# A change to a kernel

A Trainium2 kernel in Tile. Each change is traced through the code before it is run; then its result is given, and at the end why.

## The inputs

From the reference program:

~~~python
D_MODEL = 2048
BATCH = 1
SEQ = 256
DEPTH = 4
N_MIXERS = 3
N_META = 16
GRID_W = 64
NA_WIN_ROWS = 8
NA_WIN_COLS = 16
Q_BLOCK = 128
A_HEADS = 16
A_HEAD_DIM = D_MODEL // A_HEADS
A_WIDTH = A_HEADS * A_HEAD_DIM
B_HEADS = 8
B_HEAD_DIM = D_MODEL // (2 * B_HEADS)
B_WIDTH = 2 * B_HEADS * B_HEAD_DIM
C_HEADS = 16
C_KV_HEADS = 4
C_HEAD_DIM = D_MODEL // C_HEADS
C_WIDTH = C_HEADS * C_HEAD_DIM
C_WINDOW = 128
N_A = (DEPTH + 2) // 3
N_B = (DEPTH + 1) // 3
N_C = DEPTH // 3
DEEPNORM_ALPHA = (2 * DEPTH) ** 0.25
DEEPNORM_BETA = (8 * DEPTH) ** -0.25
LN_EPS = 1e-5
RMS_EPS = 1e-5
NEG_INF = -1e30
kernel_name = 'hybrid_na_diff_swa_deepnorm_encoder'
F32 = jnp.float32
_drawn_inputs = setup_inputs
def setup_inputs(seed: int = 0) -> dict:
    key = jax.random.key(seed)
    ks = jax.random.split(key, 16)
    nrm = jax.random.normal
    d_in = D_MODEL ** -0.5
    x = nrm(ks[0], (BATCH, SEQ, D_MODEL), F32)
    meta_tokens = nrm(ks[1], (N_META, D_MODEL), F32)
    w_in_a = nrm(ks[2], (N_A, D_MODEL, 4 * A_WIDTH), F32) * d_in
    rpb_a = nrm(ks[3], (N_A, A_HEADS, 2 * NA_WIN_ROWS - 1, 2 * NA_WIN_COLS - 1), F32) * 0.1
    w_in_b = nrm(ks[4], (N_B, D_MODEL, 4 * B_WIDTH), F32) * d_in
    lam_q1_b = nrm(ks[5], (N_B, B_HEAD_DIM), F32) * 0.1
    lam_k1_b = nrm(ks[6], (N_B, B_HEAD_DIM), F32) * 0.1
    lam_q2_b = nrm(ks[7], (N_B, B_HEAD_DIM), F32) * 0.1
    lam_k2_b = nrm(ks[8], (N_B, B_HEAD_DIM), F32) * 0.1
    subln_g_b = 1.0 + 0.02 * nrm(ks[9], (N_B, 2 * B_HEAD_DIM), F32)
    w_in_c = nrm(ks[10], (N_C, D_MODEL, 2 * C_WIDTH + 2 * C_KV_HEADS * C_HEAD_DIM), F32) * d_in
    sink_c = nrm(ks[11], (N_C, C_HEADS), F32)
    w_out = nrm(ks[12], (DEPTH, D_MODEL, D_MODEL), F32) * (D_MODEL ** -0.5) * DEEPNORM_BETA
    ln_g = 1.0 + 0.02 * nrm(ks[13], (DEPTH, D_MODEL), F32)
    ln_b = 0.02 * nrm(ks[14], (DEPTH, D_MODEL), F32)
    return {'x': x, 'meta_tokens': meta_tokens, 'w_in_a': w_in_a, 'rpb_a': rpb_a,
            'w_in_b': w_in_b, 'lam_q1_b': lam_q1_b, 'lam_k1_b': lam_k1_b,
            'lam_q2_b': lam_q2_b, 'lam_k2_b': lam_k2_b, 'subln_g_b': subln_g_b,
            'w_in_c': w_in_c, 'sink_c': sink_c, 'w_out': w_out, 'ln_g': ln_g, 'ln_b': ln_b}
def setup_inputs(seed=0):
    import zlib
    import numpy as np
    out = dict(_drawn_inputs(seed))
    spreads = {}
    factors = {'rpb_a': 8.0,
     'lam_q1_b': 6.143,
     'lam_k1_b': 3.459,
     'lam_q2_b': 4.277,
     'lam_k2_b': 8.0,
     'subln_g_b': 8.0,
     'sink_c': 8.0}
    for name, (base, spread) in spreads.items():
        noise = np.random.default_rng([zlib.crc32(name.encode()), seed]).standard_normal(out[name].shape)
        drawn = base * np.exp(spread * noise) if base else spread * noise
        out[name] = jnp.asarray(drawn.astype(out[name].dtype))
    for name, factor in factors.items():
        out[name] = (out[name] * factor).astype(out[name].dtype)
    return out
~~~

## The kernel

This version passes the check below. Parts that the changes do not touch are left out, as marked.

~~~python
import math
from contextlib import ExitStack
import numpy as np
import concourse.bass as bass
import concourse.tile as tile
from concourse import mybir
from concourse._compat import with_exitstack
from concourse.masks import make_identity
F32 = mybir.dt.float32
F32R = mybir.dt.float32r
AF = mybir.ActivationFunctionType
ALU = mybir.AluOpType
AX = mybir.AxisListType
D = 2048
KT = D // 128
SEQ = 256
META = 16
NTOK = SEQ + META
GRID_W = 64
ROWS = SEQ // GRID_W
DEPTH = 4
KINDS = ("A", "B", "C", "A")
NKEY = 176
ALPHA = (2 * DEPTH) ** 0.25
QSCALE = 128.0 ** -0.5
LAMBDA_INIT = 0.8 - 0.6 * math.exp(-0.3 * 1)
GRAN = 4
CHUNK = 4
LOOKAHEAD = 9
DEFER = 4
BUFS = {"raw": 3, "wh": LOOKAHEAD + 1, "wl": LOOKAHEAD + 1, "qh": 2, "ql": 2, "kh": 2, "kl": 2,
        "vs": 2, "ez": 1, "gate": 3, "bias": 2, "s": 3, "s2": 2, "nm": 4, "sm": 4, "nm2": 4, "sm2": 4,
        "ph": 1, "pl": 1, "pmh": 1, "pml": 1, "ht": 3, "r": 4, "gb": 2, "vh": 2, "vl": 2, "vmh": 2, "vml": 2, "mt": 2,
        "os": 2, "sq": 2, "y": 1}
BANKS = {"acc": 3, "sc": 2, "tr": 2, "o": 1}
POS = np.array(
# ... lines 37 to 40 left out
REAL = POS[POS >= 0]
def in_tiles(kind):
    t = []
    if kind == "A":
        for h in range(16):
            t += [(("q", h), h), (("k", h), 16 + h), (("v", h), 32 + h), (("z", h), 48 + h)]
    elif kind == "B":
        for h in range(8):
            t += [(("q", 2 * h), 2 * h), (("k", 2 * h), 16 + 2 * h),
                  (("q", 2 * h + 1), 2 * h + 1), (("k", 2 * h + 1), 16 + 2 * h + 1),
                  (("v", 2 * h), 32 + 2 * h), (("v", 2 * h + 1), 32 + 2 * h + 1),
                  (("z", 2 * h), 48 + 2 * h), (("z", 2 * h + 1), 48 + 2 * h + 1)]
    else:
        for g in range(4):
            h = 4 * g
            t += [(("k", g), 16 + g), (("v", g), 20 + g)]
            order = [("q", h), ("q", h + 1), ("z", h), ("q", h + 2), ("z", h + 1),
                     ("q", h + 3), ("z", h + 2), ("z", h + 3)]
            t += [((n, i), i if n == "q" else 24 + i) for n, i in order]
    return t
def granules(layer):
    out = []
    t = in_tiles(KINDS[layer])
    if layer == 0:
        for k0 in range(0, KT, GRAN):
            out += [("in", e, k0, key) for key, e in t[:3]]
        t = t[3:]
    else:
        for key, e in t[:2]:
            out += [("in", e, k0, key) for k0 in range(0, KT - GRAN, GRAN)]
        out += [("in", e, KT - GRAN, key) for key, e in t[:2]]
        t = t[2:]
    for key, e in t:
        out += [("in", e, k0, key) for k0 in range(0, KT, GRAN)]
    for m in range(3):
        out += [("out", m, k0, ("o", m)) for k0 in range(0, KT - GRAN, GRAN)]
    out += [("out", m, KT - GRAN, ("o", m)) for m in range(3)]
    for m in range(3, KT):
        out += [("out", m, k0, ("o", m)) for k0 in range(0, KT, GRAN)]
    return out
def whole(t):
    return t.rearrange("p a b -> p (a b)")[:, :NTOK]
def grid(t):
    return t[:, :, 0:128]
def wide(t):
    return t.rearrange("p a b -> p (a b)")[:, :NTOK + 2]
class Emit:
    def __init__(self, ctx, tc, wts, xT, bias_a, dist_b, dist_c, lam_in, subln, sink, lnp, out):
        self.nc = nc = tc.nc
        self.tc = tc
        self.wts, self.bias_a, self.out = wts, bias_a, out
        self.sb = ctx.enter_context(tc.tile_pool(name="sb", bufs=1))
        self.ps = ctx.enter_context(tc.tile_pool(name="ps", bufs=1, space=bass.MemoryType.PSUM))
        self.n = 0
        self.tasks = []
        self.slot = 0
        self.ready = {}
        self.raw = []
        self.split = []
        self.seq = []
        self.inputs = (xT, dist_b, dist_c, lam_in, subln, sink, lnp)
    def st(self, shape, dt, tag):
        self.n += 1
        return self.sb.tile(shape, dt, tag=tag, name=f"{tag}_{self.n}", bufs=BUFS.get(tag, 1))
    def pt(self, tag):
        self.n += 1
        return self.ps.tile([128, 512], F32, tag=tag, name=f"{tag}_{self.n}", bufs=BANKS[tag])
    def tok(self, dt, tag):
        return self.st([128, 2, 144], dt, tag)
    def ptok(self, tag):
        return self.pt(tag)[:, :288].rearrange("p (a b) -> p a b", b=144)
    def mm3(self, out, lh, ll, rh, rl, start=True, stop=True):
        mm = self.nc.tensor.matmul
        mm(out, lhsT=lh, rhs=rh, start=start, stop=False)
        mm(out, lhsT=lh, rhs=rl, start=False, stop=False)
        mm(out, lhsT=ll, rhs=rh, start=False, stop=stop)
    def hilo(self, src, hi, lo, scale=None):
        nc = self.nc
        if scale is None:
            nc.scalar.copy(out=hi, in_=src)
            nc.vector.tensor_sub(out=lo, in0=src, in1=hi.bitcast(F32))
        else:
            nc.scalar.activation(hi, src, AF.Copy, scale=scale)
            nc.vector.scalar_tensor_tensor(out=lo, in0=src, scalar=scale, in1=hi.bitcast(F32),
                                           op0=ALU.mult, op1=ALU.subtract)
    def need(self, key, lag):
        while key not in self.ready or self.slot < self.ready[key][0] + lag:
            yield
        return self.ready[key][1]
    def done(self, key, val=None):
        self.ready[key] = (self.slot, val)
    def step(self):
        self.slot += 1
        live = []
        for t in self.tasks:
            try:
                next(t)
                live.append(t)
            except StopIteration:
                pass
        self.tasks = live
    def drain(self, key):
        n = 0
        while key not in self.ready:
            self.step()
            n += 1
            assert n < 1000, key
    def load_chunk(self, c):
        raw = self.st([128, CHUNK, GRAN, 128], F32, "raw")
        src = self.wts[c].rearrange("p (g k c) -> p g k c", g=CHUNK, k=GRAN)
        if c < 3:
            for g in range(CHUNK):
                self.nc.sync.dma_start(out=raw[:, g], in_=src[:, g])
        else:
            self.nc.sync.dma_start(out=raw, in_=src)
        self.raw.append(raw)
    def split_to(self, n):
        n = min(n, len(self.seq))
        while len(self.split) < n:
            i = len(self.split)
            while len(self.raw) <= i // CHUNK:
                self.load_chunk(len(self.raw))
            src = self.raw[i // CHUNK][:, i % CHUNK]
            wh = self.st([128, GRAN, 128], F32R, "wh")
            wl = self.st([128, GRAN, 128], F32R, "wl")
            self.hilo(src, wh, wl)
            self.split.append((wh, wl))
            if i % CHUNK == 0:
                while len(self.raw) < min(i // CHUNK + 3, self.wts.shape[0]):
                    self.load_chunk(len(self.raw))
    def setup(self, nlayers):
        nc = self.nc
        xT, dist_b, dist_c, lam_in, subln, sink, lnp = self.inputs
        nc.scalar.preload_act_table_set("natural_log_exp_and_others")
        self.seq = [(l,) + g for l in range(nlayers) for g in granules(l)]
        self.hset, self.yset = "h", "y"
        self.hh, self.hl, self.d, self.hres, self.uh, self.ul = ([None] * KT for _ in range(6))
        x = [self.tok(F32, f"yh{k}") for k in range(KT)]
        for kc in range(KT // GRAN):
            for k in range(kc * GRAN, kc * GRAN + GRAN):
                nc.sync.dma_start(out=whole(x[k]), in_=xT[k])
            if kc < 3:
                self.load_chunk(kc)
        for kc in range(KT // GRAN):
            for k in range(kc * GRAN, kc * GRAN + GRAN):
                self.hh[k], self.hl[k] = self.tok(F32R, f"hh{k}"), self.tok(F32R, f"hl{k}")
                self.hilo(whole(x[k]), whole(self.hh[k]), whole(self.hl[k]))
            self.split_to(min(3 * (kc + 1), LOOKAHEAD))
        self.ident = self.st([128, 128], F32, "ident")
        make_identity(nc, self.ident)
        self.ones = self.st([128, 128], F32, "ones")
        nc.gpsimd.memset(self.ones, 1.0)
        self.zero = self.st([META, NTOK], F32, "zero")
        nc.gpsimd.memset(self.zero, 0.0)
        self.lnp = self.st([128, DEPTH, KT, 2], F32, "lnp")
        nc.gpsimd.dma_start(out=self.lnp, in_=lnp)
        self.lnh, self.lnl = (self.st([128, DEPTH, KT, 2], F32R, n) for n in ("lnh", "lnl"))
        self.hilo(self.lnp, self.lnh, self.lnl)
        self.dist_in = {"B": dist_b, "C": dist_c}
        lam4 = self.st([128, 4], F32, "lam4")
        nc.gpsimd.dma_start(out=lam4, in_=lam_in)
        self.gcol = self.st([128, 2], F32, "gcol")
        nc.gpsimd.dma_start(out=self.gcol, in_=subln)
        self.sinkn = self.st([128, 16], F32, "sinkn")
        nc.gpsimd.dma_start(out=self.sinkn, in_=sink)
        nc.gpsimd.tensor_scalar_mul(self.gcol, self.gcol, 1.0 - LAMBDA_INIT)
        nc.gpsimd.tensor_scalar_mul(self.sinkn, self.sinkn, -1.0)
        self.lam4 = lam4
    def lam_task(self):
# ... lines 210 to 216 left out
        p = self.pt("tr")
        nc.tensor.matmul(p[:, :2], lhsT=self.ones, rhs=prod, start=True, stop=True)
        yield
        e = self.st([128, 2], F32, "lame")
        nc.scalar.activation(e, p[:, :2], AF.Exp)
        self.nlam = self.st([128, 1], F32, "nlam")
        nc.vector.tensor_sub(self.nlam, e[:, 1:2], e[:, 0:1])
        nc.vector.tensor_scalar_add(self.nlam, self.nlam, -LAMBDA_INIT)
    def evac_split(self, key, acc, scale, view):
        n = key[0]
        hi, lo = self.tok(F32R, n + "h"), self.tok(F32R, n + "l")
        self.hilo(view(acc), view(hi), view(lo), scale)
        f = lambda t: t.rearrange("p a b -> p (a b)")
        self.done(key, (f(hi), f(lo)))
    def evac_gate(self, key, acc, view):
        nc = self.nc
        ez, zc = self.tok(F32, "ez"), self.tok(F32, "gate")
        nc.scalar.activation(view(ez), view(acc), AF.Exp, scale=-1.0)
        nc.scalar.copy(out=view(zc), in_=view(acc))
        nc.gpsimd.tensor_scalar_add(view(ez), view(ez), 1.0)
        yield
        nc.vector.reciprocal(view(ez), view(ez))
        nc.gpsimd.tensor_tensor(out=view(zc), in0=view(zc), in1=view(ez), op=ALU.mult)
        self.done(key, zc)
    def finish(self, k, y, view):
        nc = self.nc
        yh, yl = self.tok(F32R, f"{self.yset}h{k}"), self.tok(F32R, f"{self.yset}l{k}")
        nc.scalar.copy(out=view(yh), in_=view(y))
        nc.gpsimd.tensor_tensor(out=view(yl), in0=view(y), in1=view(yh).bitcast(F32), op=ALU.subtract)
        self.yh[k], self.yl[k] = yh, yl
        self.done(("y", k))
    def on_in(self, kind, key, acc, last):
        n, i = key
        view = grid if last and n in "qz" else whole
        if n == "q":
            self.evac_split(key, acc, QSCALE, view)
            if kind == "A":
                self.tasks.append(self.attn_a(i, last))
            elif kind == "B" and i % 2 == 0:
                self.tasks.append(self.attn_b(i // 2))
            elif kind == "C":
                self.tasks.append(self.attn_c(i))
        elif n == "k":
            self.evac_split(key, acc, None, view)
        elif n == "v":
            vs = self.tok(F32, "vs")
            self.nc.scalar.copy(out=whole(vs), in_=whole(acc))
            self.done(key, whole(vs))
            if kind == "C":
                self.tasks.append(self.vt_c(i))
        else:
            yield from self.evac_gate(key, acc, view)
    def attn_a(self, h, last):
        nc, ident = self.nc, self.ident
        bias = self.st([128, 2, NKEY], F32, "bias")
        nc.sync.dma_start(out=bias, in_=self.bias_a[self.layer // 3, h])
        qh, ql = yield from self.need(("q", h), 2)
        kh, kl = yield from self.need(("k", h), 2)
        sc = self.pt("sc")
        for t in range(2):
# ... lines 277 to 310 left out
        ph, pl = self.st([88, 512], F32R, "ph"), self.st([88, 512], F32R, "pl")
        self.hilo(tr[:88, :], ph, pl)
        vs = yield from self.need(("v", h), 2)
# ... lines 314 to 321 left out
        vh, vl = self.st([88, 512], F32R, "vh"), self.st([88, 512], F32R, "vl")
# ... lines 323 to 336 left out
        yield
        view = grid if last else whole
        y = self.tok(F32, "y")
        nc.vector.tensor_mul(view(y), view(o), view(gate))
        self.finish(h, y, view)
    def attn_b(self, h):
        nc, ident = self.nc, self.ident
        bias = self.st([128, 2, NTOK], F32, "bias")
        nc.gpsimd.tensor_scalar_mul(bias, self.dist, -(2.0 ** (-8.0 * (h + 1) / 8)))
        tiles = ((0, 128, slice(0, 128)), (1, 128, slice(144, 272)), (2, META, slice(128, 144)))
        e, sums = [], []
        for j in range(2):
            qh, ql = yield from self.need(("q", 2 * h + j), 2)
            kh, kl = yield from self.need(("k", 2 * h + j), 2)
            s = self.st([128, 2, NTOK], F32, "s")
            s2 = self.st([META, NTOK], F32, "s2")
            nm, sm = self.st([128, 2], F32, "nm"), self.st([128, 2], F32, "sm")
            nm2, sm2 = self.st([META, 1], F32, "nm2"), self.st([META, 1], F32, "sm2")
            for t, rows, qs in tiles:
                sc = self.pt("sc")
                self.mm3(sc[:rows, :NTOK], qh[:, qs], ql[:, qs], kh[:, :NTOK], kl[:, :NTOK])
                yield
                dst = s[:, t] if t < 2 else s2
                b = bias[:, t] if t < 2 else self.zero
                m_ = nm[:, t:t + 1] if t < 2 else nm2
                a_ = sm[:, t:t + 1] if t < 2 else sm2
                nc.vector.tensor_tensor_reduce(out=dst, in0=sc[:rows, :NTOK], in1=b, scale=-1.0, scalar=3.0e38,
                                               op0=ALU.add, op1=ALU.min, accum_out=m_)
                nc.scalar.activation(dst, dst, AF.Exp, bias=m_, scale=-1.0, accum_out=a_)
            yield
            nc.vector.reciprocal(sm, sm)
# ... lines 368 to 386 left out
        for c, (rows, ks) in enumerate(keys):
# ... lines 388 to 391 left out
        vh, vl = self.st([128, 512], F32R, "vh"), self.st([128, 512], F32R, "vl")
# ... lines 393 to 396 left out
        for c, (rows, ks) in enumerate(keys):
# ... lines 398 to 427 left out
        rs = yield from self.rsqrt(ss[:, :NTOK], 1.0 / 256)
        for i in range(2):
# ... lines 430 to 435 left out
            self.finish(2 * h + i, y, whole)
    def rsqrt(self, src, scale, view=None):
        nc = self.nc
        x, y, t = (whole(self.tok(F32, "rs" + c)) for c in "xyt")
        nc.scalar.activation(y, src, AF.Ln, bias=1e-5, scale=scale)
        nc.scalar.activation(y, y, AF.Exp, scale=-0.5)
        nc.vector.tensor_scalar(out=x, in0=src, scalar1=scale, scalar2=1e-5, op0=ALU.mult, op1=ALU.add)
        nc.vector.scalar_tensor_tensor(out=t, in0=y, scalar=-0.5, in1=y, op0=ALU.mult, op1=ALU.mult)
        nc.vector.tensor_mul(t, t, x)
        nc.vector.scalar_tensor_tensor(out=y, in0=t, scalar=1.5, in1=y, op0=ALU.add, op1=ALU.mult)
        return y
        yield
    def vt_c(self, g):
        nc = self.nc
        vs = yield from self.need(("v", g), 2)
        tr, tr2 = self.pt("tr"), self.pt("tr")
        nc.tensor.transpose(tr[:, 0:128], vs[:, 0:128], self.ident)
        nc.tensor.transpose(tr[:, 128:256], vs[:, 144:272], self.ident)
        nc.tensor.transpose(tr2[:META, 0:128], vs[:, 128:144], self.ident)
        yield
        vh, vl = self.st([128, 256], F32R, "vh"), self.st([128, 256], F32R, "vl")
        wh, wl = self.st([META, 128], F32R, "vmh"), self.st([META, 128], F32R, "vml")
        self.hilo(tr[:, :256], vh, vl)
        self.hilo(tr2[:META, :128], wh, wl)
        self.done(("vt", g), (vh, vl, wh, wl))
    def attn_c(self, h):
        nc, ident = self.nc, self.ident
        g = h // 4
        bias = self.st([128, 2, NTOK], F32, "bias")
        nc.gpsimd.tensor_scalar_mul(bias, self.dist, -(2.0 ** (-8.0 * (h + 1) / 16)))
        s = self.st([128, 2, NTOK + 1], F32, "s")
        s2 = self.st([META, META + 1], F32, "s2")
        nc.gpsimd.tensor_copy(s[:, 0, NTOK:], self.sinkn[:, h:h + 1])
        nc.gpsimd.tensor_copy(s[:, 1, NTOK:], self.sinkn[:, h:h + 1])
        nc.gpsimd.tensor_copy(s2[:, META:], self.sinkn[:META, h:h + 1])
        nm, sm = self.st([128, 2], F32, "nm"), self.st([128, 2], F32, "sm")
        nm2, sm2 = self.st([META, 1], F32, "nm2"), self.st([META, 1], F32, "sm2")
        qh, ql = yield from self.need(("q", h), 2)
        kh, kl = yield from self.need(("k", g), 2)
        ms = slice(128, 144)
# ... lines 476 to 492 left out
        nc.scalar.activation(s2, s2, AF.Exp, bias=nm2, scale=-1.0, accum_out=sm2)
# ... lines 494 to 508 left out
        ph, pl = self.st([128, 2, 2, 128], F32R, "ph"), self.st([128, 2, 2, 128], F32R, "pl")
# ... lines 510 to 512 left out
        vh, vl, wh, wl = yield from self.need(("vt", g), 2)
# ... lines 514 to 516 left out
        self.mm3(whole(o), wh, wl, mh, ml, start=True, stop=False)
        for c in range(2):
            cs = slice(c * 128, (c + 1) * 128)
            self.mm3(grid(o), vh[:, cs], vl[:, cs], ph[:, c], pl[:, c], start=False, stop=(c == 1))
        gate = yield from self.need(("z", h), 0)
        yield
        y = self.tok(F32, "y")
        nc.vector.tensor_mul(whole(y), whole(o), whole(gate))
        self.finish(h, y, whole)
    def residual(self, m, view):
        self.hres[m] = self.tok(F32, "ht")
        self.nc.gpsimd.tensor_tensor(out=view(self.hres[m]), in0=view(self.hh[m]).bitcast(F32),
                                     in1=view(self.hl[m]).bitcast(F32), op=ALU.add)
    def on_out(self, l, hset, m, acc, view, last):
        nc = self.nc
        self.d[m] = self.tok(F32, f"{hset}l{m}" if last else "r")
        r = view(self.d[m])
        nc.vector.scalar_tensor_tensor(out=r, in0=view(self.hres[m]), scalar=ALPHA, in1=view(acc),
                                       op0=ALU.mult, op1=ALU.add)
        if m < 4:
            if m == 0:
                self.s1, self.s2 = self.tok(F32, "os"), self.tok(F32, "os")
                return
            a = view(self.d[0]) if m == 1 else view(self.s1)
            nc.gpsimd.tensor_tensor(out=view(self.s1), in0=a, in1=r, op=ALU.add)
            if m < 3:
                return
            yield
            yield
            yield
            pp = self.ptok("sc")
            nc.tensor.matmul(view(pp), lhsT=self.ones, rhs=view(self.s1), start=True, stop=True)
            yield
            self.piv = self.tok(F32, "ez")
            nc.scalar.activation(view(self.piv), view(pp), AF.Copy, scale=1.0 / 512)
            for i in range(4):
                self.accum(l, hset, i, view, last)
                yield
            return
        while ("d", l, m - 1) not in self.ready:
            yield
        self.accum(l, hset, m, view, last)
        if m == KT - 1:
            yield from self.norm_stats(l, view)
            if not last:
                yield from self.norm_all(l)
    def accum(self, l, hset, m, view, last):
        nc = self.nc
        d = view(self.d[m])
        eng = nc.gpsimd if m < 4 else nc.vector
        eng.tensor_tensor(out=d, in0=d, in1=view(self.piv), op=ALU.subtract)
        if not last:
            g = self.lnp[:, l, m, 0:1]
            uh, ul = self.tok(F32R, f"{hset}h{m}"), self.tok(F32R, f"{hset}l{m}")
            nc.scalar.activation(whole(uh), d, AF.Copy, scale=g)
            nc.vector.scalar_tensor_tensor(out=whole(ul), in0=d, scalar=g, in1=whole(uh).bitcast(F32),
                                           op0=ALU.mult, op1=ALU.subtract)
            for u, c in ((uh, self.lnh), (ul, self.lnl)):
                nc.gpsimd.tensor_copy(out=wide(u)[:, NTOK:], in_=c[:, l, m].bitcast(F32))
            self.uh[m], self.ul[m] = uh, ul
        sq = view(self.s2) if m == 0 else view(self.tok(F32, "sq"))
        nc.scalar.activation(sq, d, AF.Square)
        if m == 0:
            nc.gpsimd.tensor_copy(view(self.s1), d)
        elif m < KT - 1:
            nc.gpsimd.tensor_tensor(out=view(self.s1), in0=view(self.s1), in1=d, op=ALU.add)
            nc.gpsimd.tensor_tensor(out=view(self.s2), in0=view(self.s2), in1=sq, op=ALU.add)
        self.lastsq = sq
        self.done(("d", l, m))
    def norm_stats(self, l, view):
        nc = self.nc
        s1, s2, d, sq = view(self.s1), view(self.s2), view(self.d[KT - 1]), self.lastsq
        yield
        p1, p2 = self.ptok("sc"), self.ptok("sc")
        nc.tensor.matmul(view(p1), lhsT=self.ones, rhs=s1, start=True, stop=False)
        nc.tensor.matmul(view(p2), lhsT=self.ones, rhs=s2, start=True, stop=False)
        yield
        nc.tensor.matmul(view(p1), lhsT=self.ones, rhs=d, start=False, stop=True)
        nc.tensor.matmul(view(p2), lhsT=self.ones, rhs=sq, start=False, stop=True)
        yield
        negmu = s1
        nc.vector.tensor_scalar_mul(negmu, view(p1), -1.0 / D)
        x, y, t = (view(self.tok(F32, "rs" + c)) for c in "xyt")
        nc.scalar.activation(t, negmu, AF.Square)
        nc.vector.scalar_tensor_tensor(out=x, in0=view(p2), scalar=1.0 / D, in1=t, op0=ALU.mult, op1=ALU.subtract)
        nc.scalar.activation(y, x, AF.Ln, bias=1e-5)
        nc.scalar.activation(y, y, AF.Exp, scale=-0.5)
        nc.vector.scalar_tensor_tensor(out=t, in0=y, scalar=-0.5, in1=y, op0=ALU.mult, op1=ALU.mult)
        nc.vector.scalar_tensor_tensor(out=t, in0=x, scalar=1e-5, in1=t, op0=ALU.add, op1=ALU.mult)
        nc.vector.scalar_tensor_tensor(out=y, in0=t, scalar=1.5, in1=y, op0=ALU.add, op1=ALU.mult)
        self.done(("stats", l), (negmu, y))
    def norm_all(self, l):
        nc = self.nc
        negmu, rstd = self.ready[("stats", l)][1]
        uh, ul = self.uh, self.ul
        t = [None] * KT
        def load(k):
            t[k] = whole(self.tok(F32, "r"))
            nc.gpsimd.tensor_tensor(out=t[k], in0=whole(uh[k]).bitcast(F32), in1=whole(ul[k]).bitcast(F32), op=ALU.add)
        for k in range(4):
            load(k)
        for k in range(KT):
            g, b = self.lnp[:, l, k, 0:1], self.lnp[:, l, k, 1:2]
            nc.vector.scalar_tensor_tensor(out=t[k], in0=negmu, scalar=g, in1=t[k], op0=ALU.mult, op1=ALU.add)
            (nc.gpsimd if k % 2 else nc.vector).tensor_tensor(out=t[k], in0=t[k], in1=rstd, op=ALU.mult)
            hh, hl = self.tok(F32R, f"{self.hset}h{k}"), self.tok(F32R, f"{self.hset}l{k}")
            nc.scalar.activation(whole(hh), t[k], AF.Identity, bias=b)
            nc.vector.scalar_tensor_tensor(out=whole(hl), in0=t[k], scalar=b, in1=whole(hh).bitcast(F32),
                                           op0=ALU.add, op1=ALU.subtract)
            self.hh[k], self.hl[k] = hh, hl
            self.done(("h", l, k))
            if k + 4 < KT:
                load(k + 4)
            if k % 2:
                yield
    def norm_last(self, l, k):
        nc = self.nc
        negmu, rstd = self.ready[("stats", l)][1]
        h = grid(self.d[k])
        g, b = self.lnp[:, l, k, 0:1], self.lnp[:, l, k, 1:2]
        eng = nc.gpsimd if k % 3 == 1 else nc.vector
        eng.tensor_tensor(out=h, in0=h, in1=negmu, op=ALU.add)
        eng.tensor_tensor(out=h, in0=h, in1=rstd, op=ALU.mult)
        nc.scalar.activation(h, h, AF.Identity, bias=b, scale=g)
        nc.sync.dma_start(out=self.out[k].rearrange("p (a b) -> p a b", a=2), in_=h)
    def normed(self, l, kind, key, acc, last):
        nc = self.nc
        negmu, rstd = yield from self.need(("stats", l - 1), 0)
        a = wide(acc)
        gb = self.st([128, 2], F32, "gb")
        nc.vector.tensor_copy(out=gb, in_=a[:, NTOK:])
        p = self.tok(F32, "ht")
        t = whole(p)
        nc.vector.scalar_tensor_tensor(out=t, in0=negmu, scalar=gb[:, 0:1], in1=a[:, :NTOK], op0=ALU.mult, op1=ALU.add)
        nc.vector.tensor_mul(t, t, rstd)
        nc.vector.tensor_scalar_add(t, t, gb[:, 1:2])
        yield from self.on_in(kind, key, p, last)
    def run(self, nlayers):
        nc = self.nc
        self.setup(nlayers)
        self.tasks.append(self.lam_task())
        gi = 0
        for l in range(nlayers):
            kind, last = KINDS[l], l == nlayers - 1
            self.layer = l
            if l:
                self.hset, self.yset = self.yset, self.hset
            for n in [n for n in self.ready if n[0] in "qkvzy" or n[0] == "vt"]:
                del self.ready[n]
            self.yh, self.yl = [None] * KT, [None] * KT
            accs = {}
            if kind in self.dist_in:
                self.dist = self.st([128, 2, NTOK], F32, "dist")
                nc.gpsimd.dma_start(out=self.dist, in_=self.dist_in[kind])
            early = {key for key, _ in in_tiles(kind)[:DEFER]} if l else set()
            gridded = last and kind == "A"
            for which, e, k0, key in granules(l):
                self.step()
                self.split_to(gi + LOOKAHEAD)
                ks = range(k0, k0 + GRAN)
                if key in early:
                    for k in ks:
                        self.drain(("d", l - 1, k))
                    sh, sl, view = self.uh, self.ul, wide
                elif which == "in":
                    for k in ks if l else ():
                        self.drain(("h", l - 1, k))
                    sh, sl = self.hh, self.hl
                    view = grid if gridded and key[0] in "qz" else whole
                else:
                    for k in ks:
                        self.drain(("y", k))
                    sh, sl = self.yh, self.yl
                    view = grid if last else whole
                    if k0 == 0:
                        self.residual(e, view)
                if key not in accs:
                    accs[key] = self.ptok("acc")
                acc = view(accs[key])
                wh, wl = self.split[gi]
                self.split[gi] = None
                for j, k in enumerate(ks):
                    self.mm3(acc, wh[:, j], wl[:, j], view(sh[k]), view(sl[k]),
                             start=(k == 0), stop=(k == KT - 1))
                gi += 1
                if k0 + GRAN == KT:
                    a = accs.pop(key)
                    if key in early:
                        self.tasks.append(self.normed(l, kind, key, a, gridded))
                    elif which == "in":
                        self.tasks.append(self.on_in(kind, key, a, gridded))
                    else:
                        self.tasks.append(self.on_out(l, self.hset, e, a, view, last))
        self.drain(("stats", nlayers - 1))
        for k in range(KT):
            self.norm_last(nlayers - 1, k)
@with_exitstack
def hybrid_encoder(ctx, tc, nlayers, *args):
    with tc.manual_schedule():
        Emit(ctx, tc, *args).run(nlayers)
def weight_chunks(mats, nlayers):
    views = [[m.reshape(KT, 128, -1, 128) for m in p] for p in mats]
    seq = [(l,) + g for l in range(nlayers) for g in granules(l)]
    out = np.empty((len(seq) // CHUNK, 128, CHUNK, GRAN, 128), np.float32)
    for i, (l, which, e, k0, _) in enumerate(seq):
        out[i // CHUNK, :, i % CHUNK] = views[l][which == "out"][k0:k0 + GRAN, :, e].transpose(1, 0, 2)
    return out.reshape(len(out), 128, -1)
def window_bias(rpb):
    keypos = POS
    tiles = []
# ... lines 727 to 738 left out
def distances(window):
    d = np.zeros((128, 2, NTOK), np.float32)
    for t in range(2):
        q = POS[144 * t:144 * t + 128]
        dist = np.abs(q[:, None] - POS[None]).astype(np.float32)
        if window:
            dist[dist > window] = 1e33
        d[:, t] = np.where(POS[None] < 0, 0.0, dist)
    return d
def kernel(x, meta_tokens, w_in_a, rpb_a, w_in_b, lam_q1_b, lam_k1_b, lam_q2_b, lam_k2_b,
# ... lines 749 to 757 left out
    lnp = np.stack([a(ln_g), a(ln_b)], 1).reshape(DEPTH, 2, KT, 128).transpose(3, 0, 2, 1)
# ... lines 759 to 771 left out
    args = [nc.dram_tensor(n, v.shape, mybir.dt.from_np(v.dtype), kind="ExternalInput").ap()
            for n, v in arrays.items()]
    args.append(nc.dram_tensor("out_h", (KT, 128, SEQ), F32, kind="ExternalOutput").ap())
# ... lines 775 to 782 left out
~~~

## The check

Each version is built for the chip and then run in the instruction-level simulator with its race detector on. The run must end, and the outputs must be finite and agree with the reference within bounds. A version can fail by a data race, a semaphore race, a deadlock, NaN or inf, wrong values, a read of memory that it has not written, or a refusal by the build. The simulator fills memory that was never written with NaN and refuses most reads of bytes that still belong to an earlier tile. Tile gives a tile its slot at its first write; tiles of one tag take their slots in the order in which the code first writes them, while other ready work may be reordered; a deadlock over slots is found when the kernel is built.

## Change 1, to the kernel above

~~~diff
--- before.py
+++ after.py
@@ -26,11 +26,10 @@
 LAMBDA_INIT = 0.8 - 0.6 * math.exp(-0.3 * 1)
 GRAN = 4
 CHUNK = 4
-LOOKAHEAD = 9
-DEFER = 4
+LOOKAHEAD = 8
 BUFS = {"raw": 3, "wh": LOOKAHEAD + 1, "wl": LOOKAHEAD + 1, "qh": 2, "ql": 2, "kh": 2, "kl": 2,
         "vs": 2, "ez": 1, "gate": 3, "bias": 2, "s": 3, "s2": 2, "nm": 4, "sm": 4, "nm2": 4, "sm2": 4,
-        "ph": 1, "pl": 1, "pmh": 1, "pml": 1, "ht": 3, "r": 4, "gb": 2, "vh": 2, "vl": 2, "vmh": 2, "vml": 2, "mt": 2,
+        "ph": 1, "pl": 1, "pmh": 1, "pml": 1, "ht": 4, "r": 4, "gb": 2, "vh": 2, "vl": 2, "vmh": 2, "vml": 2, "mt": 2,
         "os": 2, "sq": 2, "y": 1}
 BANKS = {"acc": 3, "sc": 2, "tr": 2, "o": 1}
 POS = np.array(
@@ -84,6 +83,8 @@
     return t[:, :, 0:128]
 def wide(t):
     return t.rearrange("p a b -> p (a b)")[:, :NTOK + 2]
+def grid_wide(t):
+    return t[:, :, 0:130]
 class Emit:
     def __init__(self, ctx, tc, wts, xT, bias_a, dist_b, dist_c, lam_in, subln, sink, lnp, out):
         self.nc = nc = tc.nc
@@ -173,8 +174,7 @@
         xT, dist_b, dist_c, lam_in, subln, sink, lnp = self.inputs
         nc.scalar.preload_act_table_set("natural_log_exp_and_others")
         self.seq = [(l,) + g for l in range(nlayers) for g in granules(l)]
-        self.hset, self.yset = "h", "y"
-        self.hh, self.hl, self.d, self.hres, self.uh, self.ul = ([None] * KT for _ in range(6))
+        self.uh, self.ul, self.d, self.hres, self.pre = ([None] * KT for _ in range(5))
         x = [self.tok(F32, f"yh{k}") for k in range(KT)]
         for kc in range(KT // GRAN):
             for k in range(kc * GRAN, kc * GRAN + GRAN):
@@ -183,19 +183,21 @@
                 self.load_chunk(kc)
         for kc in range(KT // GRAN):
             for k in range(kc * GRAN, kc * GRAN + GRAN):
-                self.hh[k], self.hl[k] = self.tok(F32R, f"hh{k}"), self.tok(F32R, f"hl{k}")
-                self.hilo(whole(x[k]), whole(self.hh[k]), whole(self.hl[k]))
+                self.uh[k], self.ul[k] = self.tok(F32R, f"hh{k}"), self.tok(F32R, f"hl{k}")
+                self.hilo(whole(x[k]), whole(self.uh[k]), whole(self.ul[k]))
             self.split_to(min(3 * (kc + 1), LOOKAHEAD))
         self.ident = self.st([128, 128], F32, "ident")
         make_identity(nc, self.ident)
         self.ones = self.st([128, 128], F32, "ones")
         nc.gpsimd.memset(self.ones, 1.0)
-        self.zero = self.st([META, NTOK], F32, "zero")
+        self.zero = self.st([META, META], F32, "zero")
         nc.gpsimd.memset(self.zero, 0.0)
         self.lnp = self.st([128, DEPTH, KT, 2], F32, "lnp")
         nc.gpsimd.dma_start(out=self.lnp, in_=lnp)
         self.lnh, self.lnl = (self.st([128, DEPTH, KT, 2], F32R, n) for n in ("lnh", "lnl"))
         self.hilo(self.lnp, self.lnh, self.lnl)
+        self.lnab = self.st([128, DEPTH, KT], F32, "lnab")
+        nc.gpsimd.tensor_scalar_mul(self.lnab, self.lnp[:, :, :, 1], ALPHA)
         self.dist_in = {"B": dist_b, "C": dist_c}
         lam4 = self.st([128, 4], F32, "lam4")
         nc.gpsimd.dma_start(out=lam4, in_=lam_in)
@@ -222,50 +224,79 @@
         self.nlam = self.st([128, 1], F32, "nlam")
         nc.vector.tensor_sub(self.nlam, e[:, 1:2], e[:, 0:1])
         nc.vector.tensor_scalar_add(self.nlam, self.nlam, -LAMBDA_INIT)
-    def evac_split(self, key, acc, scale, view):
+    def rows(self, acc, view, l, scale=None):
+        nc = self.nc
+        if l == 0:
+            return view(acc), None
+        negmu, rstd, rstd_q = yield from self.need(("stats", l - 1), 0)
+        gb = self.st([128, 2], F32, "gb")
+        nc.vector.tensor_copy(out=gb, in_=wide(acc)[:, NTOK:])
+        t = self.tok(F32, "ht")
+        nc.vector.scalar_tensor_tensor(out=view(t), in0=view(negmu), scalar=gb[:, 0:1], in1=view(acc),
+                                       op0=ALU.mult, op1=ALU.add)
+        if scale:
+            nc.gpsimd.tensor_scalar_mul(gb[:, 1:2], gb[:, 1:2], scale)
+        nc.gpsimd.tensor_tensor(out=view(t), in0=view(t), in1=view(rstd_q if scale else rstd), op=ALU.mult)
+        yield
+        return view(t), gb[:, 1:2]
+    def add_col(self, out, x, b):
+        if b is None:
+            self.nc.scalar.copy(out=out, in_=x)
+        else:
+            self.nc.scalar.activation(out, x, AF.Identity, bias=b)
+    def evac_split(self, key, acc, scale, view, l):
         n = key[0]
+        x, b = yield from self.rows(acc, view, l, scale)
         hi, lo = self.tok(F32R, n + "h"), self.tok(F32R, n + "l")
-        self.hilo(view(acc), view(hi), view(lo), scale)
+        if b is None:
+            self.hilo(x, view(hi), view(lo), scale)
+        else:
+            self.add_col(view(hi), x, b)
+            self.nc.vector.scalar_tensor_tensor(out=view(lo), in0=x, scalar=b, in1=view(hi).bitcast(F32),
+                                                op0=ALU.add, op1=ALU.subtract)
         f = lambda t: t.rearrange("p a b -> p (a b)")
         self.done(key, (f(hi), f(lo)))
-    def evac_gate(self, key, acc, view):
-        nc = self.nc
+    def evac_gate(self, key, acc, view, l):
+        nc = self.nc
+        x, b = yield from self.rows(acc, view, l)
         ez, zc = self.tok(F32, "ez"), self.tok(F32, "gate")
-        nc.scalar.activation(view(ez), view(acc), AF.Exp, scale=-1.0)
-        nc.scalar.copy(out=view(zc), in_=view(acc))
-        nc.gpsimd.tensor_scalar_add(view(ez), view(ez), 1.0)
+        self.add_col(view(zc), x, b)
+        nc.scalar.activation(view(ez), view(zc), AF.Exp, scale=-1.0)
+        nc.gpsimd.tensor_scalar(out=view(ez), in0=view(ez), scalar1=1.0, scalar2=1.0, op0=ALU.mult, op1=ALU.add)
         yield
         nc.vector.reciprocal(view(ez), view(ez))
         nc.gpsimd.tensor_tensor(out=view(zc), in0=view(zc), in1=view(ez), op=ALU.mult)
         self.done(key, zc)
     def finish(self, k, y, view):
         nc = self.nc
-        yh, yl = self.tok(F32R, f"{self.yset}h{k}"), self.tok(F32R, f"{self.yset}l{k}")
+        yh, yl = self.tok(F32R, f"yh{k}"), self.tok(F32R, f"yl{k}")
         nc.scalar.copy(out=view(yh), in_=view(y))
         nc.gpsimd.tensor_tensor(out=view(yl), in0=view(y), in1=view(yh).bitcast(F32), op=ALU.subtract)
         self.yh[k], self.yl[k] = yh, yl
         self.done(("y", k))
-    def on_in(self, kind, key, acc, last):
+    def on_in(self, l, key, acc, last):
         n, i = key
+        kind = KINDS[l]
         view = grid if last and n in "qz" else whole
         if n == "q":
-            self.evac_split(key, acc, QSCALE, view)
             if kind == "A":
                 self.tasks.append(self.attn_a(i, last))
             elif kind == "B" and i % 2 == 0:
                 self.tasks.append(self.attn_b(i // 2))
             elif kind == "C":
                 self.tasks.append(self.attn_c(i))
+            yield from self.evac_split(key, acc, QSCALE, view, l)
         elif n == "k":
-            self.evac_split(key, acc, None, view)
+            yield from self.evac_split(key, acc, None, view, l)
         elif n == "v":
-            vs = self.tok(F32, "vs")
-            self.nc.scalar.copy(out=whole(vs), in_=whole(acc))
-            self.done(key, whole(vs))
             if kind == "C":
                 self.tasks.append(self.vt_c(i))
+            x, b = yield from self.rows(acc, view, l)
+            vs = self.tok(F32, "vs")
+            self.add_col(whole(vs), x, b)
+            self.done(key, whole(vs))
         else:
-            yield from self.evac_gate(key, acc, view)
+            yield from self.evac_gate(key, acc, view, l)
     def attn_a(self, h, last):
         nc, ident = self.nc, self.ident
         bias = self.st([128, 2, NKEY], F32, "bias")
@@ -342,7 +373,7 @@
     def attn_b(self, h):
         nc, ident = self.nc, self.ident
         bias = self.st([128, 2, NTOK], F32, "bias")
-        nc.gpsimd.tensor_scalar_mul(bias, self.dist, -(2.0 ** (-8.0 * (h + 1) / 8)))
+        nc.gpsimd.tensor_scalar(out=bias, in0=self.dist, scalar1=-(2.0 ** (-8.0 * (h + 1) / 8)), scalar2=0.0, op0=ALU.mult, op1=ALU.add)
         tiles = ((0, 128, slice(0, 128)), (1, 128, slice(144, 272)), (2, META, slice(128, 144)))
         e, sums = [], []
         for j in range(2):
@@ -357,7 +388,7 @@
                 self.mm3(sc[:rows, :NTOK], qh[:, qs], ql[:, qs], kh[:, :NTOK], kl[:, :NTOK])
                 yield
                 dst = s[:, t] if t < 2 else s2
-                b = bias[:, t] if t < 2 else self.zero
+                b = bias[:, t] if t < 2 else self.zero[:, 0:1].to_broadcast([META, NTOK])
                 m_ = nm[:, t:t + 1] if t < 2 else nm2
                 a_ = sm[:, t:t + 1] if t < 2 else sm2
                 nc.vector.tensor_tensor_reduce(out=dst, in0=sc[:rows, :NTOK], in1=b, scale=-1.0, scalar=3.0e38,
@@ -462,7 +493,7 @@
         nc, ident = self.nc, self.ident
         g = h // 4
         bias = self.st([128, 2, NTOK], F32, "bias")
-        nc.gpsimd.tensor_scalar_mul(bias, self.dist, -(2.0 ** (-8.0 * (h + 1) / 16)))
+        nc.gpsimd.tensor_scalar(out=bias, in0=self.dist, scalar1=-(2.0 ** (-8.0 * (h + 1) / 16)), scalar2=0.0, op0=ALU.mult, op1=ALU.add)
         s = self.st([128, 2, NTOK + 1], F32, "s")
         s2 = self.st([META, META + 1], F32, "s2")
         nc.gpsimd.tensor_copy(s[:, 0, NTOK:], self.sinkn[:, h:h + 1])
@@ -523,16 +554,31 @@
         y = self.tok(F32, "y")
         nc.vector.tensor_mul(whole(y), whole(o), whole(gate))
         self.finish(h, y, whole)
-    def residual(self, m, view):
-        self.hres[m] = self.tok(F32, "ht")
-        self.nc.gpsimd.tensor_tensor(out=view(self.hres[m]), in0=view(self.hh[m]).bitcast(F32),
-                                     in1=view(self.hl[m]).bitcast(F32), op=ALU.add)
-    def on_out(self, l, hset, m, acc, view, last):
-        nc = self.nc
-        self.d[m] = self.tok(F32, f"{hset}l{m}" if last else "r")
+    def residual(self, l, m, view):
+        nc = self.nc
+        t = self.tok(F32, "ht")
+        self.hres[m], self.pre[m] = t, False
+        h = view(t)
+        nc.gpsimd.tensor_tensor(out=h, in0=view(self.uh[m]).bitcast(F32), in1=view(self.ul[m]).bitcast(F32), op=ALU.add)
+        if l:
+            negmu, rstd, _ = self.ready[("stats", l - 1)][1]
+            nc.vector.scalar_tensor_tensor(out=h, in0=view(negmu), scalar=self.lnp[:, l - 1, m, 0:1], in1=h,
+                                           op0=ALU.mult, op1=ALU.add)
+            nc.gpsimd.tensor_tensor(out=h, in0=h, in1=view(rstd), op=ALU.mult)
+            yield
+            nc.scalar.activation(h, h, AF.Identity, bias=self.lnab[:, l - 1, m:m + 1], scale=ALPHA)
+        else:
+            yield
+            nc.scalar.activation(h, h, AF.Copy, scale=ALPHA)
+        if m > 4:
+            yield
+            nc.gpsimd.tensor_tensor(out=h, in0=h, in1=view(self.piv), op=ALU.subtract)
+            self.pre[m] = True
+    def on_out(self, l, m, acc, view, last):
+        nc = self.nc
+        self.d[m] = self.tok(F32, f"hl{m}" if last else "r")
         r = view(self.d[m])
-        nc.vector.scalar_tensor_tensor(out=r, in0=view(self.hres[m]), scalar=ALPHA, in1=view(acc),
-                                       op0=ALU.mult, op1=ALU.add)
+        nc.vector.tensor_add(r, view(self.hres[m]), view(acc))
         if m < 4:
             if m == 0:
                 self.s1, self.s2 = self.tok(F32, "os"), self.tok(F32, "os")
@@ -550,24 +596,23 @@
             self.piv = self.tok(F32, "ez")
             nc.scalar.activation(view(self.piv), view(pp), AF.Copy, scale=1.0 / 512)
             for i in range(4):
-                self.accum(l, hset, i, view, last)
+                self.accum(l, i, view, last)
                 yield
             return
         while ("d", l, m - 1) not in self.ready:
             yield
-        self.accum(l, hset, m, view, last)
+        self.accum(l, m, view, last)
         if m == KT - 1:
-            yield from self.norm_stats(l, view)
-            if not last:
-                yield from self.norm_all(l)
-    def accum(self, l, hset, m, view, last):
+            yield from self.norm_stats(l, view, last)
+    def accum(self, l, m, view, last):
         nc = self.nc
         d = view(self.d[m])
-        eng = nc.gpsimd if m < 4 else nc.vector
-        eng.tensor_tensor(out=d, in0=d, in1=view(self.piv), op=ALU.subtract)
+        if not self.pre[m]:
+            eng = nc.gpsimd if m < 4 else nc.vector
+            eng.tensor_tensor(out=d, in0=d, in1=view(self.piv), op=ALU.subtract)
         if not last:
             g = self.lnp[:, l, m, 0:1]
-            uh, ul = self.tok(F32R, f"{hset}h{m}"), self.tok(F32R, f"{hset}l{m}")
+            uh, ul = self.tok(F32R, f"hh{m}"), self.tok(F32R, f"hl{m}")
             nc.scalar.activation(whole(uh), d, AF.Copy, scale=g)
             nc.vector.scalar_tensor_tensor(out=whole(ul), in0=d, scalar=g, in1=whole(uh).bitcast(F32),
                                            op0=ALU.mult, op1=ALU.subtract)
@@ -583,7 +628,7 @@
             nc.gpsimd.tensor_tensor(out=view(self.s2), in0=view(self.s2), in1=sq, op=ALU.add)
         self.lastsq = sq
         self.done(("d", l, m))
-    def norm_stats(self, l, view):
+    def norm_stats(self, l, view, last):
         nc = self.nc
         s1, s2, d, sq = view(self.s1), view(self.s2), view(self.d[KT - 1]), self.lastsq
         yield
@@ -594,44 +639,23 @@
         nc.tensor.matmul(view(p1), lhsT=self.ones, rhs=d, start=False, stop=True)
         nc.tensor.matmul(view(p2), lhsT=self.ones, rhs=sq, start=False, stop=True)
         yield
-        negmu = s1
+        stats = [self.tok(F32, n) for n in ("negmu", "rstd", "rstdq")]
+        negmu, rstd, rstd_q = (view(t) for t in stats)
+        x, t = (view(self.tok(F32, "rs" + c)) for c in "xt")
         nc.vector.tensor_scalar_mul(negmu, view(p1), -1.0 / D)
-        x, y, t = (view(self.tok(F32, "rs" + c)) for c in "xyt")
         nc.scalar.activation(t, negmu, AF.Square)
         nc.vector.scalar_tensor_tensor(out=x, in0=view(p2), scalar=1.0 / D, in1=t, op0=ALU.mult, op1=ALU.subtract)
-        nc.scalar.activation(y, x, AF.Ln, bias=1e-5)
-        nc.scalar.activation(y, y, AF.Exp, scale=-0.5)
-        nc.vector.scalar_tensor_tensor(out=t, in0=y, scalar=-0.5, in1=y, op0=ALU.mult, op1=ALU.mult)
+        nc.scalar.activation(rstd, x, AF.Ln, bias=1e-5)
+        nc.scalar.activation(rstd, rstd, AF.Exp, scale=-0.5)
+        nc.vector.scalar_tensor_tensor(out=t, in0=rstd, scalar=-0.5, in1=rstd, op0=ALU.mult, op1=ALU.mult)
         nc.vector.scalar_tensor_tensor(out=t, in0=x, scalar=1e-5, in1=t, op0=ALU.add, op1=ALU.mult)
-        nc.vector.scalar_tensor_tensor(out=y, in0=t, scalar=1.5, in1=y, op0=ALU.add, op1=ALU.mult)
-        self.done(("stats", l), (negmu, y))
-    def norm_all(self, l):
-        nc = self.nc
-        negmu, rstd = self.ready[("stats", l)][1]
-        uh, ul = self.uh, self.ul
-        t = [None] * KT
-        def load(k):
-            t[k] = whole(self.tok(F32, "r"))
-            nc.gpsimd.tensor_tensor(out=t[k], in0=whole(uh[k]).bitcast(F32), in1=whole(ul[k]).bitcast(F32), op=ALU.add)
-        for k in range(4):
-            load(k)
-        for k in range(KT):
-            g, b = self.lnp[:, l, k, 0:1], self.lnp[:, l, k, 1:2]
-            nc.vector.scalar_tensor_tensor(out=t[k], in0=negmu, scalar=g, in1=t[k], op0=ALU.mult, op1=ALU.add)
-            (nc.gpsimd if k % 2 else nc.vector).tensor_tensor(out=t[k], in0=t[k], in1=rstd, op=ALU.mult)
-            hh, hl = self.tok(F32R, f"{self.hset}h{k}"), self.tok(F32R, f"{self.hset}l{k}")
-            nc.scalar.activation(whole(hh), t[k], AF.Identity, bias=b)
-            nc.vector.scalar_tensor_tensor(out=whole(hl), in0=t[k], scalar=b, in1=whole(hh).bitcast(F32),
-                                           op0=ALU.add, op1=ALU.subtract)
-            self.hh[k], self.hl[k] = hh, hl
-            self.done(("h", l, k))
-            if k + 4 < KT:
-                load(k + 4)
-            if k % 2:
-                yield
+        nc.vector.scalar_tensor_tensor(out=rstd, in0=t, scalar=1.5, in1=rstd, op0=ALU.add, op1=ALU.mult)
+        if not last:
+            nc.scalar.activation(rstd_q, rstd, AF.Copy, scale=QSCALE)
+        self.done(("stats", l), stats)
     def norm_last(self, l, k):
         nc = self.nc
-        negmu, rstd = self.ready[("stats", l)][1]
+        negmu, rstd = (grid(t) for t in self.ready[("stats", l)][1][:2])
         h = grid(self.d[k])
         g, b = self.lnp[:, l, k, 0:1], self.lnp[:, l, k, 1:2]
         eng = nc.gpsimd if k % 3 == 1 else nc.vector
@@ -639,18 +663,6 @@
         eng.tensor_tensor(out=h, in0=h, in1=rstd, op=ALU.mult)
         nc.scalar.activation(h, h, AF.Identity, bias=b, scale=g)
         nc.sync.dma_start(out=self.out[k].rearrange("p (a b) -> p a b", a=2), in_=h)
-    def normed(self, l, kind, key, acc, last):
-        nc = self.nc
-        negmu, rstd = yield from self.need(("stats", l - 1), 0)
-        a = wide(acc)
-        gb = self.st([128, 2], F32, "gb")
-        nc.vector.tensor_copy(out=gb, in_=a[:, NTOK:])
-        p = self.tok(F32, "ht")
-        t = whole(p)
-        nc.vector.scalar_tensor_tensor(out=t, in0=negmu, scalar=gb[:, 0:1], in1=a[:, :NTOK], op0=ALU.mult, op1=ALU.add)
-        nc.vector.tensor_mul(t, t, rstd)
-        nc.vector.tensor_scalar_add(t, t, gb[:, 1:2])
-        yield from self.on_in(kind, key, p, last)
     def run(self, nlayers):
         nc = self.nc
         self.setup(nlayers)
@@ -659,8 +671,6 @@
         for l in range(nlayers):
             kind, last = KINDS[l], l == nlayers - 1
             self.layer = l
-            if l:
-                self.hset, self.yset = self.yset, self.hset
             for n in [n for n in self.ready if n[0] in "qkvzy" or n[0] == "vt"]:
                 del self.ready[n]
             self.yh, self.yl = [None] * KT, [None] * KT
@@ -668,28 +678,24 @@
             if kind in self.dist_in:
                 self.dist = self.st([128, 2, NTOK], F32, "dist")
                 nc.gpsimd.dma_start(out=self.dist, in_=self.dist_in[kind])
-            early = {key for key, _ in in_tiles(kind)[:DEFER]} if l else set()
             gridded = last and kind == "A"
             for which, e, k0, key in granules(l):
                 self.step()
                 self.split_to(gi + LOOKAHEAD)
                 ks = range(k0, k0 + GRAN)
-                if key in early:
-                    for k in ks:
+                if which == "in":
+                    for k in ks if l else ():
                         self.drain(("d", l - 1, k))
-                    sh, sl, view = self.uh, self.ul, wide
-                elif which == "in":
-                    for k in ks if l else ():
-                        self.drain(("h", l - 1, k))
-                    sh, sl = self.hh, self.hl
-                    view = grid if gridded and key[0] in "qz" else whole
+                    sh, sl = self.uh, self.ul
+                    full = not (gridded and key[0] in "qz")
+                    view = (wide if full else grid_wide) if l else (whole if full else grid)
                 else:
                     for k in ks:
                         self.drain(("y", k))
                     sh, sl = self.yh, self.yl
                     view = grid if last else whole
                     if k0 == 0:
-                        self.residual(e, view)
+                        self.tasks.append(self.residual(l, e, view))
                 if key not in accs:
                     accs[key] = self.ptok("acc")
                 acc = view(accs[key])
@@ -701,12 +707,10 @@
                 gi += 1
                 if k0 + GRAN == KT:
                     a = accs.pop(key)
-                    if key in early:
-                        self.tasks.append(self.normed(l, kind, key, a, gridded))
-                    elif which == "in":
-                        self.tasks.append(self.on_in(kind, key, a, gridded))
+                    if which == "in":
+                        self.tasks.append(self.on_in(l, key, a, gridded))
                     else:
-                        self.tasks.append(self.on_out(l, self.hset, e, a, view, last))
+                        self.tasks.append(self.on_out(l, e, a, view, last))
         self.drain(("stats", nlayers - 1))
         for k in range(KT):
             self.norm_last(nlayers - 1, k)
~~~

### Trace

**Step 1. The hunks.**
- Constants: `LOOKAHEAD` 9 to 8 (`wh`, `wl` 10 to 9 slots); `DEFER` goes; `ht` 3 to 4.
- `grid_wide`: `[:, :, 0:130]`.
- `setup`: `hh/hl` become `uh/ul`, `hset/yset` go, `zero` shrinks to [16,16], `lnab` [128,4,16] appears.
- `rows`, `add_col`, `evac_*`, `finish`, `on_in`: every layer above 0 normalises at evacuation through `gb` and `ht`.
- `attn_b`, `attn_c`: gpsimd two-op bias; `zero` broadcast.
- `residual` becomes a task; `accum` uses `pre`.
- `norm_stats`: tags `negmu`, `rstd`, `rstdq`; `norm_all` and `normed` go.
- `run`: all "in" granules use `uh/ul`, with wide views above layer 0.

**Step 2. Lookahead and space.** At granule gi, `split_to(gi + 8)` splits through gi+7. That tile reuses the slot of gi-2, whose matmuls were already emitted. At gi=0, setup has split 0..7 (3, 6, 8). Raw: i=4 loads chunk 3 into chunk 0's slot after splits 0..3. Bytes per partition: minus 2×2048 for `wh/wl` and 1024 for `zero`, plus 3×1152, 1152 for `ht` and 256 for `lnab`: −5120 + 4864 = −256. Space does not grow.

**Step 3. `grid_wide`: are columns 272 and 273 covered?** The tile is [128, 2, 144], so half 1 columns 0..129 are flat 144..273, and half 0 gives 0..129. The operand `uh` has 0..271 from `whole(uh)` and 272..273 from `wide(u)[:, NTOK:]`, both in `accum`. The accumulator gets 260 columns in one bank, and readers take `grid` and `wide(acc)[:, NTOK:]`, all written. Layer 0 lacks the two columns, but `if l else (whole if full else grid)` keeps it off them.

**Step 4. Does the algebra hold?** The u tile holds g·d, so acc is W·(g d), column 272 is W·g and column 273 W·b. `rows` forms (negmu·Wg + acc)·rstd, and `add_col` adds Wb. For q, `rstd_q` is rstd·QSCALE and `gb[:, 1:2]` is scaled by the same factor. Its lo part uses the same x and b as hi. For the residual: (uh+ul + negmu·g)·rstd, then ALPHA·t + `lnab`, with `lnab` = ALPHA·b. `on_out` dropped the ALPHA multiply accordingly, and layer 0 uses `AF.Copy, scale=ALPHA`. The values agree.

**Step 5. Is `self.piv` the current one in `residual` for m>4?** `on_out(3)` is appended after granule (3,12). Its first four advances fall at (4,0), (4,4), (4,8), (4,12); the fifth, at (5,0), writes piv. `residual(5)` is appended later in that granule and subtracts on its third advance, at (5,12). `on_out(5)` adds only one step later. Middle trip m=10 has the same 4, 8, 12 pattern; m=15 also. m=4 has `pre` False, so `accum` subtracts. Each tile is shifted exactly once.

**Step 6. `ht` slots.** Residuals 0, 1, 2 hold three, while `on_out(0)` reads its tile at the step of (1,12). `residual(3)` first writes after (3,0), when all three adds are emitted. In-phase tiles live from one advance to the next; at most two overlap when stats arrive. Four slots suffice. `gb` has two slots for the same two.

**Step 7. Could accumulators lock against the stats?** Three `acc` banks. Layer l tiles 0 and 1 finish before stats, and the PE must reach the stats matmuls before needing a fourth bank. d15 is produced in the drain of (tile 0, 12), in the same advance as the first yield of `norm_stats`. Stats follow three steps later: (tile 1, 12), (tile 2, 0), (tile 2, 4). `on_out(15)` precedes the `on_in` tasks in the list, so tiles 0 and 1 are read in that step. Tile 3 needs a bank three granules later. The release is emitted before the claim; this suspicion is answered.

**Step 8. One buffer per `hh{k}`, `hl{k}`.** The new uh[m] goes over the tile that layer l read. Its readers are the in matmuls, finished in emission, and `residual(l, m)`, which runs before `on_out(m)` and so before `accum(m)`. The last layer writes d into `hl{m}` in `on_out`, likewise after the residual read. `yh/yl` are read by out matmuls of layer l-1 before any `finish` of layer l. `negmu`, `rstd` of l-1 are last read by `residual(l, 15)`, ahead of `norm_stats(l)`.

**Step 9. Attention timing.** q, k, v and z evacuations each move by one step in layers above 0, and the wait on z moves alike: in layer C, gate completion goes from +10 to +11 after q's end and the next head's start from +7 to +8. The `o` bank relation is therefore preserved, though the hidden lines of `attn_c` and `attn_a` are not shown. Attention tasks now start before stats: `attn_a(0)` and `attn_b(0)` write only `bias` before `need`, and its former holders have finished. `vt_c` waits on `("v", g)`. The gate's `ez`, one slot, follows the final read of piv, since d15 precedes stats.

**Step 10. Engines and operands.** The Trainium skill's PSUM page bars GpSimd from PSUM; the new gpsimd operands, `t`, `gb`, `ez`, `h` and `bias` among them, are all SBUF. At layer 0 the PSUM view is read by ScalarE and VectorE only. The VectorE `tensor_add(r, hres, acc)` has one PSUM input, within that page's limit. `zero[:, 0:1].to_broadcast` reads bytes set by the memset of [16,16]. `rstdq` of the last layer is neither written nor read: `norm_last` takes `[:2]`.

**Step 11. Last layer views.** piv, residual, d and stats are all `grid`, and `norm_last` takes `grid(t)`. The layer 3 `rows` and `residual` read layer 2 stats, written `whole`. No unwritten column is touched.

**Step 12. Weighing.** No fault was followed to its end. The riskiest new access is the read of `wide(acc)[:, NTOK:]` under `grid_wide`, closed by `t[:, :, 0:130]` reaching flat column 273. Next is the reuse of `hl{m}`, closed by the residual's emission ahead of `on_out`. The remaining doubt lies in unseen attention lines and builder behaviour. The forecast is a pass.

Verdict before the run: it passes the check (chance of passing: 86 in 100).

### Result

The version passed the check.

## Why change 1 passed

A near version deadlocked:

~~~text
DeadlockException: Deadlock detected!
Tile raw_1596_8249 (needed by I-8250, InstDMACopy from kernel.py::156) is waiting for a slot of tag 'raw' of pool 'sb' (bufs=3); all of that tag's slots are held by raw_1536_7951, raw_1552_8048, raw_1573_8150.
Tile hh0_1580_8192 (needed by I-8194, InstTensorCopy from kernel.py::274) is waiting for a slot of tag 'hh0' of pool 'sb' (bufs=1); all of that tag's slots are held by hh0_1216_6320.
If the tiles on a line above must be live at the same time, raise bufs= for their tag or give some of them another tag.
  line 782, in kernel: with tile.TileContext(nc) as tc:
~~~

From that version to this one (the hunks that bear on the fault; 3 others are left out):

~~~diff
--- before.py
+++ after.py
@@ -175,5 +175,4 @@
         nc.scalar.preload_act_table_set("natural_log_exp_and_others")
         self.seq = [(l,) + g for l in range(nlayers) for g in granules(l)]
-        self.hset, self.yset = "h", "y"
         self.uh, self.ul, self.d, self.hres, self.pre = ([None] * KT for _ in range(5))
         x = [self.tok(F32, f"yh{k}") for k in range(KT)]
@@ -271,5 +270,5 @@
     def finish(self, k, y, view):
         nc = self.nc
-        yh, yl = self.tok(F32R, f"{self.yset}h{k}"), self.tok(F32R, f"{self.yset}l{k}")
+        yh, yl = self.tok(F32R, f"yh{k}"), self.tok(F32R, f"yl{k}")
         nc.scalar.copy(out=view(yh), in_=view(y))
         nc.gpsimd.tensor_tensor(out=view(yl), in0=view(y), in1=view(yh).bitcast(F32), op=ALU.subtract)
@@ -614,5 +613,5 @@
         if not last:
             g = self.lnp[:, l, m, 0:1]
-            uh, ul = self.tok(F32R, f"{hset}h{m}"), self.tok(F32R, f"{hset}l{m}")
+            uh, ul = self.tok(F32R, f"hh{m}"), self.tok(F32R, f"hl{m}")
             nc.scalar.activation(whole(uh), d, AF.Copy, scale=g)
             nc.vector.scalar_tensor_tensor(out=whole(ul), in0=d, scalar=g, in1=whole(uh).bitcast(F32),
@@ -673,6 +672,4 @@
             kind, last = KINDS[l], l == nlayers - 1
             self.layer = l
-            if l:
-                self.hset, self.yset = self.yset, self.hset
             for n in [n for n in self.ready if n[0] in "qkvzy" or n[0] == "vt"]:
                 del self.ready[n]
~~~

The easiest place to break is where each layer's `y` goes. Without `norm_all`, `uh/ul` are all that layer l holds of its input: every "in" granule reads them, and so does `residual`. `finish` runs while those reads are still to come, so it must use other slots; `f"yh{k}"` and `f"yl{k}"` ensure that.

The near version still swaps `self.hset, self.yset` at each layer above 0. Layer 0's `accum` had put `uh` in tag `hh0` (`hset` was "h"). In layer 1 `yset` is "h", so `finish` asks for `hh0` as well. The message shows it: `hh0_1580_8192`, needed by InstTensorCopy I-8194 (the copy in `finish`), waits on `hh0_1216_6320`, with one slot. The holder's remaining readers come later in the code, and likely wait behind that copy through ScalarE's weight splits; the full `raw` tag is likely that same jam.

In the kernel before the change, `norm_all` rewrote the normalised input under the swapped set, so the swap was safe there. The rule, from code and message: a tag with one slot cannot serve a new tile while later code reads the old one, if those reads wait behind the new tile's first write. Tile finds this while building, so nothing reaches a chip.

The trace in hindsight. The forecast was right. Step 8 decided it. Step 7 is false: "d15 is produced in the drain of (tile 0, 12)" and stats at "(tile 1, 12), (tile 2, 0), (tile 2, 4)". d14 is ready at step (15,0), so `on_out(15)` makes d15 at step (tile 0, 0); stats follow three steps on, at (tile 1, 0). So "Layer l tiles 0 and 1 finish before stats" and "tiles 0 and 1 are read in that step" are false too: both finish after the stats, and are first read at (tile 1, 12) and (tile 2, 0), still before tile 3 claims a bank. Step 9 is false in "Attention tasks now start before stats": the first `on_in` advances at (tile 1, 12), after them. Neither changes the conclusion. Step 9's timing also leaned on left-out attention lines; the pass settles that doubt, and slot deadlock, for the build and simulator only.

To carry over. When a change removes the copy that let two tag sets alternate between layers, list every later reader of the tile that stays, and check that no earlier write in the code asks for its single-slot tag.
